# A change to a kernel

A Trainium2 kernel in raw Bass for eight cores. Each change is traced through the code before it is run; then its result is given, and at the end why.

## The inputs

From the reference program:

~~~python
D_MODEL = 1024
BATCH = 32
SEQ = 256
DEPTH = 1
DEC_BATCH = 4
DEC_SEQ = 1024
GRID_W = 64
RET_HEADS = 4
RET_DK = D_MODEL // 8
RET_DV = D_MODEL // 8
RET_QK = RET_HEADS * RET_DK
RET_WIDTH = RET_HEADS * RET_DV
RET_CHUNK = 128
HY_WIDTH = D_MODEL // 2
HY_ORDER = 2
HY_EMB_BANDS = 16
HY_EMB = 1 + 2 * HY_EMB_BANDS
HY_FILTER_HIDDEN = 64
HY_FAST_DECAY = 0.3
HY_SLOW_DECAY = 1.5
HY_TARGET = 1e-2
SHORT_CONV = 3
D_FF = -(-8 * D_MODEL // (3 * 256)) * 256
N_IN = 2 * RET_QK + 2 * RET_WIDTH + 3 * HY_WIDTH + 2 * D_MODEL
N_MOD = 6
EPS = 1e-6
def setup_inputs(seed: int = 0) -> dict:
    key = jax.random.key(seed)
    ks = jax.random.split(key, 32)
    f32 = jnp.float32
    def nrm(k, shape, scale):
        return jax.random.normal(k, shape, f32) * scale
    st_shape = (DEC_BATCH, DEPTH, RET_HEADS, RET_DK, RET_DV)
    decay_init = jnp.log(2.0 ** (5.0 + jnp.arange(RET_HEADS, dtype=f32)) - 1.0)
    return {
        'x_prompt': nrm(ks[0], (BATCH, SEQ, D_MODEL), 1.0),
        'x_sample': nrm(ks[1], (DEC_BATCH, DEC_SEQ, D_MODEL), 1.0),
        'state_ret_fwd': nrm(ks[2], st_shape, 0.5),
        'state_ret_bwd': nrm(ks[3], st_shape, 0.5),
        'c': nrm(ks[4], (DEC_BATCH, D_MODEL), 1.0),
        'c_ctx': nrm(ks[5], (D_MODEL,), 1.0),
        'norm1_g': 1.0 + nrm(ks[6], (DEPTH, D_MODEL), 0.02),
        'norm2_g': 1.0 + nrm(ks[7], (DEPTH, D_MODEL), 0.02),
        'w_ada': nrm(ks[8], (DEPTH, D_MODEL, N_MOD * D_MODEL), 0.3 * D_MODEL ** -0.5),
        'b_ada': nrm(ks[9], (DEPTH, N_MOD * D_MODEL), 0.02),
        'w_in': nrm(ks[10], (DEPTH, D_MODEL, N_IN), D_MODEL ** -0.5),
        'ret_decay_fwd': decay_init[None] + nrm(ks[11], (DEPTH, RET_HEADS), 0.1),
        'ret_decay_bwd': decay_init[None] + nrm(ks[12], (DEPTH, RET_HEADS), 0.1),
        'hy_conv_w': nrm(ks[13], (DEPTH, SHORT_CONV, 3 * HY_WIDTH), SHORT_CONV ** -0.5),
        'hy_conv_b': nrm(ks[14], (DEPTH, 3 * HY_WIDTH), 0.02),
        'hy_pos_w1': nrm(ks[15], (DEPTH, HY_EMB, HY_FILTER_HIDDEN), HY_EMB ** -0.5),
        'hy_pos_b1': nrm(ks[16], (DEPTH, HY_FILTER_HIDDEN), 0.1),
        'hy_pos_w2': nrm(ks[17], (DEPTH, HY_FILTER_HIDDEN, HY_FILTER_HIDDEN), HY_FILTER_HIDDEN ** -0.5),
        'hy_pos_b2': nrm(ks[18], (DEPTH, HY_FILTER_HIDDEN), 0.1),
        'hy_pos_w3': nrm(ks[19], (DEPTH, HY_FILTER_HIDDEN, HY_ORDER * 2 * HY_WIDTH), HY_FILTER_HIDDEN ** -0.5),
        'hy_sin_freq': 1.0 + nrm(ks[20], (DEPTH, HY_FILTER_HIDDEN), 0.1),
        'hy_bias': nrm(ks[21], (DEPTH, HY_ORDER, HY_WIDTH), 0.1),
        'w_ret_o': nrm(ks[22], (DEPTH, RET_WIDTH, D_MODEL), RET_WIDTH ** -0.5),
        'w_hy_o': nrm(ks[23], (DEPTH, HY_WIDTH, D_MODEL), HY_WIDTH ** -0.5),
        'w_out': nrm(ks[24], (DEPTH, D_MODEL, D_MODEL), D_MODEL ** -0.5),
        'w_ffn_in': nrm(ks[25], (DEPTH, D_MODEL, 2 * D_FF), D_MODEL ** -0.5),
        'w_ffn_out': nrm(ks[26], (DEPTH, D_FF, D_MODEL), D_FF ** -0.5),
        'final_g': 1.0 + nrm(ks[27], (D_MODEL,), 0.02),
    }
~~~

## The kernel

This version passes the check below. Parts that the changes do not touch are left out, as marked.

~~~python
import math
from contextlib import ExitStack
import ml_dtypes
import numpy as np
import concourse.bass as bass
import concourse.mybir as mybir
from concourse.bass_utils import run_bass_kernel_spmd
F32 = mybir.dt.float32
BF16 = mybir.dt.bfloat16
AF = mybir.ActivationFunctionType
ALU = mybir.AluOpType
D = 1024
# ... lines 13 to 22 left out
        self.sem, self.known, self.at, self.n = sem, known, {}, 0
# ... lines 24 to 29 left out
class Banks:
    def __init__(self, tiles, steps, known):
        self.tiles, self.steps, self.known = tiles, steps, known
        self.of, self.latest, self.before, self.done, self.turn = {}, {}, {}, {}, {}
    def take(self, *name, ring):
        n = self.turn.get(ring, 0)
        self.turn[ring] = n + 1
        bank = ring[n % len(ring)]
        assert name not in self.of, name
        self.of[name] = bank
        self.before[name] = self.latest.get(bank)
        self.latest[bank] = name
        return self.tiles[bank][:, :]
    def __getitem__(self, name):
        return self.tiles[self.of[name if isinstance(name, tuple) else (name,)]][:, :]
    def free(self, *name):
        engine, value = self.known.get(self.before[name], ("pe", 0))
        return self.steps[engine].sem, value
    def emptied(self, engine, *name):
        self.done[name] = (engine, self.steps[engine].n)
def spread(dense, side, upto=None):
    out, n = [], 0
    for i, stage in enumerate(dense):
        out.append(stage)
        while n < len(side) * min(i + 1, upto or len(dense)) // (upto or len(dense)):
            out.append(side[n])
            n += 1
    return out
# ... lines 58 to 63 stand in the diff
MODS = [(1024, 512), (1536, 512), (0, 512), (512, 512)] + [(2048 + 256 * i, 256) for i in range(16)]
CSET = [("c0", 0), ("c0", 1), ("c1", 0), ("c1", 1)]
# ... lines 66 to 78 left out
def stage_order():
    o = [("z", 1, 0), ("z", 1, 1), ("z", 2, 0), ("z", 1, 2), ("z", 2, 1), ("z", 2, 2), ("decay",), ("win", 0), ("win", 1)]
    for i in range(12):
        if i < 10:
            o += [("eo", i, 0), ("eo", i, 1)]
        if 1 <= i < 11:
# ... lines 85 to 121 stand in the diff
            out.append(("fwd", order, j))
            if j % 2:
                out.append(("prod", order, j // 2))
# ... lines 125 to 127 left out
        for ch in range(13):
# ... lines 129 to 183 left out
def lay_out(known):
# ... lines 185 to 204 left out
    SM = es.enter_context(nc.sbuf_tensor("sm", [128, NSM], F32))
# ... lines 206 to 212 left out
    class Loads:
        def __init__(self, name):
            self.sem, self.n, self.name = sem("d_" + name), 0, name
        def __call__(self, *name):
            self.n += 16
            load_at[(self.name,) + name] = self.n
        def __getitem__(self, name):
            return known["dma"][(self.name,) + (name if isinstance(name, tuple) else (name,))] if known["dma"] else 0
    P = Steps(sem("pe_done"), known["pe"])
    A = Steps(sem("act_done"), known["act"])
    V = Steps(sem("dve_done"), known["dve"])
    G = Steps(sem("pool_done"), known["pool"])
    B = Banks(PSB, {"pe": P, "act": A, "dve": V, "pool": G}, known["banks"])
    ALL = tuple(range(8)); LOW = (0, 1, 2, 3); HIGH = (4, 5, 6, 7)
# ... lines 227 to 229 left out
    def fl(off, *shape):
        ap = R[:, off:off + 2 * math.prod(shape)].bitcast(F32)
        return ap.rearrange("p (a b) -> p a b", a=shape[0]) if len(shape) == 2 else ap
# ... lines 233 to 235 left out
    n1g = SM[:, 26:34]; n2g = SM[:, 34:42]; fgc = SM[:, 42:50]
# ... lines 237 to 240 left out
    A1 = SM[:, 352:368].rearrange("p (a b) -> p a b", a=8)
# ... lines 242 to 252 left out
    IDENT = bf(0, 128); NIDENT = bf(128, 128); HALF = bf(256, 128); NHALF = bf(384, 128)
    ONESF = fl(512, 128); ONESB = bf(768, 128); SCB = bf(896, 8, 2)
# ... lines 255 to 262 left out
    DIAG = bf(79360, 36, 128)
# ... lines 264 to 287 left out
    BSB = {("c", 0): [fl(11776, 512), fl(12800, 512)], ("c", 1): [fl(11776, 512), fl(12800, 512)], ("s", 0): [fl(11776, 512), fl(12800, 512)],
           ("s", 1): [fl(54784, 512), fl(55808, 512)]}
    MX = [bf(19968 + 512 * i, 512) for i in range(4)]
    ZT = fl(79360, 1280)[0:33, :]; PW1 = fl(81920, 64)[0:33, :]; PW2 = fl(82048, 128)[0:64, :]
    WA = [bf(11776, 8, 512), bf(15872, 8, 512), bf(38400, 8, 512), bf(42496, 8, 512)] + [bf((42496, 44544, 24064)[i % 3], 8, 256) for i in range(16)]
    XT = {"own": fl(92160, 8, 512), "oth": fl(83968, 8, 512), "c0": fl(92160, 8, 512), "c1": fl(46592, 8, 512)}
# ... lines 294 to 300 stand in the diff
    S0 = [fl(102400, 4, 128), fl(103424, 4, 128)]
    QB0 = {"own": 69120, "c0": 83968, "c1": 92160}
# ... lines 303 to 323 left out
    F2U = [(U1 + 4 * 1024, 2), (U1 + 48 * 1024, 2), (U1 + 37 * 1024, 1), (U1 + 10 * 1024, 8), (U2 + 6 * 1024, 9)]
    WF2 = [bf(off + 1024 * i, 1024) for off, n in F2U for i in range(n)]
# ... lines 326 to 332 stand in the diff
    L_tf = Loads("tf"); L_ti = Loads("ti"); L_tc = Loads("tc"); L_rc = Loads("rc")
    L_wk = Loads("wk"); L_wv = Loads("wv"); L_wq = Loads("wq"); L_wg = Loads("wg"); L_s0 = [Loads("s0%d" % i) for i in range(2)]
    L_gr = [Loads("gr%d" % i) for i in range(2)]; L_gh = [Loads("gh%d" % i) for i in range(2)]; L_wro = Loads("wro"); L_who = Loads("who"); L_wo = Loads("wo")
    L_ns = [Loads("ns%d" % i) for i in range(4)]
# ... lines 337 to 340 left out
    def tensor_program(pe):
        def z(layer, b):
            w = ZW[b]
            ps = B.take("z", layer, b, ring=LOW)
            pe.wait_ge(*B.free("z", layer, b))
            if layer == 1:
# ... lines 347 to 352 stand in the diff
        def eo(i, o):
            for s, rhs in ((0, PWE), (1, PWO)):
                ps = B.take("eo", i, o, s, ring=LOW)
                pe.wait_ge(*B.free("eo", i, o, s))
                if o == 0 and s == 0:
                    pe.wait_ge(V.sem, V["mask"])
                pe.matmul(ps, lhsT=H2T[:, i * 128:(i + 1) * 128], rhs=rhs[:, o, :], start=True, stop=True).then_inc(P.sem, 1); P("eo", i, o, s)
        def norm(i, o):
            f, n = LAGS[i]
            nT = 2 if f == "c" else 8
            if n == 0:
                B.take("norm", f, o, ring=({("c", 0): 4, ("c", 1): 5, ("s", 0): 6, ("s", 1): 7}[f, o],))
                pe.wait_ge(*B.free("norm", f, o))
            pe.wait_ge(V.sem, V["mx", i, o])
            pe.matmul(B["norm", f, o][0:1, :], lhsT=ONESB[:, 0:1], rhs=MX[(2 * i + o) % 4], start=n == 0, stop=n == nT - 1).then_inc(P.sem, 1); P("norm", i, o)
        def sums(f, o):
            ps = B.take("rn", f, o, ring=LOW)
            pe.wait_ge(*B.free("rn", f, o))
            pe.wait_ge(A.sem, A["srow", f, o])
            for cc in range(4):
                ins = pe.matmul(ps[:, cc:cc + 1], lhsT=SROW[o][0:1, cc * 128:(cc + 1) * 128], rhs=ONESF[0:1, 0:1], start=True, stop=True)
            ins.then_inc(P.sem, 1); P("rn", f, o)
        def ada(i):
# ... lines 376 to 384 left out
            ins.then_inc(P.sem, 1); P("ada", i)
        def kd(o, f, b):
# ... lines 387 to 389 left out
            for q in (1, 3, 0, 2):
                ps = B.take("kd", o, f, b, q, ring=ALL)
                pe.wait_ge(*B.free("kd", o, f, b, q))
                if q == 1:
                    if f == "c":
                        pe.wait_ge(L_ftc.sem, L_ftc["all"])
                        pe.wait_ge(V.sem, V["eo", 1, o, 1])
                    else:
                        pe.wait_ge(L_fts[b % 2].sem, L_fts[b % 2][o, b])
                        if b == 0:
                            pe.wait_ge(V.sem, V["eo", 9, o, 1])
# ... lines 401 to 403 left out
                if q == 0:
                    pe.wait_ge(G.sem, G["lo", f, o])
# ... lines 406 to 439 stand in the diff
            if t in ("own", "oth"):
                u3 = u.rearrange("p (s t) -> p s t", s=8); p3 = py.rearrange("p (s t) -> p s t", s=8)
                before, after = (tap[0], tap[2]) if t == "own" else (tap[2], tap[0])
                pe.matmul(p3[:, :, 1:64], lhsT=before, rhs=u3[:, :, 0:63], start=False, stop=False)
# ... lines 444 to 452 left out
            ins.then_inc(P.sem, 1); P("cv", t, ch)
# ... lines 454 to 458 left out
        def tr(name, ch, sign):
            ps = B.take(name, ch, ring=ALL)
            pe.wait_ge(*B.free(name, ch))
            pe.wait_ge(A.sem, A["cv", "oth", ch])
            for b in range(4):
                sl = slice(b * 128, (b + 1) * 128)
                ins = folded(ps[:, sl], CV["own", ch % 2][:, sl], CV["oth", ch % 2][:, sl], ch, sign)
            ins.then_inc(P.sem, 1); P(name, ch)
        def trc(t, ch):
            ps = B.take("trc", t, ch, ring=ALL)
            pe.wait_ge(*B.free("trc", t, ch))
            pe.wait_ge(A.sem, A["cv", t, ch])
# ... lines 471 to 474 left out
            ins.then_inc(P.sem, 1); P("trc", t, ch)
        def fwd(order, j):
# ... lines 477 to 482 left out
                        pe.wait_ge(L_tf.sem, L_tf["all"])
                        pe.wait_ge(A.sem, A["trp", 3])
                        pe.wait_ge(V.sem, V["trm", 3])
# ... lines 486 to 491 left out
                ins.then_inc(P.sem, 1); P("fwd", order, j, s)
# ... lines 493 to 498 left out
                    pe.wait_ge(L_ti.sem, L_ti["all"])
# ... lines 500 to 516 left out
        def cfwd(order, s):
            t, i = CSET[s]
            if order == 0 and s == 0:
                pe.wait_ge(L_tc.sem, L_tc["all"])
# ... lines 521 to 525 left out
                        pe.wait_ge(A.sem, A["trc", t, 3]) if order == 0 else pe.wait_ge(V.sem, V["cz1", s])
                    q = {(0, 0): 0, (1, 0): 2, (0, 1): 3, (1, 1): 1}[j, pm]
                    pe.matmul(ps, lhsT=TC[:, q * 128:(q + 1) * 128], rhs=PMC[t][:, (q // 2) * 2 + i, :], start=True, stop=True).then_inc(P.sem, 1); P("cfwd", order, s, j, pm)
# ... lines 529 to 564 left out
                pe.wait_ge(L_wk.sem, L_wk["all"])
                pe.wait_ge(L_wv.sem, L_wv["all"])
# ... lines 567 to 579 left out
                pe.wait_ge(L_wq.sem, L_wq["all"])
# ... lines 581 to 587 left out
                pe.wait_ge(L_wg.sem, L_wg["all"])
# ... lines 589 to 607 left out
            product4(ps, KD[KSLOT["own", d, c]], VT[t], c, t, True, True).then_inc(P.sem, 1); P("kv", t, d, c)
# ... lines 609 to 660 left out
                pe.wait_ge(L_gr[oc // 4].sem, L_gr[oc // 4]["all"])
                pe.wait_ge(L_gh[oc // 4].sem, L_gh[oc // 4]["all"])
# ... lines 663 to 672 left out
                    pe.wait_ge(L_wro.sem, L_wro["all"])
                    pe.wait_ge(L_who.sem, L_who["all"])
# ... lines 675 to 689 left out
                    pe.wait_ge(L_wo.sem, L_wo["all"])
# ... lines 691 to 704 left out
                    pe.wait_ge(L_f1[i][cb].sem, L_f1[i][cb]["all"])
# ... lines 706 to 710 left out
        def f2(t, oc):
            ps = B.take("f2", t, oc, ring=LOW)
            pe.wait_ge(*B.free("f2", t, oc))
# ... lines 714 to 716 left out
                    pe.wait_ge(L_f2.sem, L_f2["all"])
            for k in range(22):
# ... lines 719 to 725 stand in the diff
        for stage, *args in ORDER:
            if stage in stages:
                stages[stage](*args)
    def scalar_program(act):
# ... lines 730 to 744 left out
        def decay():
# ... lines 746 to 748 left out
            act.activation(out=SM[:, 200:208], in_=SM[:, 192:200], func=AF.Ln, bias=ONESF[:, 0:1], scale=1.0).then_inc(A.sem, 1); A("dec1")
            act.wait_ge(V.sem, V["ke"])
            act.activation(out=SM[:, 472:528], in_=SM[:, 416:472], func=AF.Exp).then_inc(A.sem, 1); A("kx")
        def win(i):
            if i == 0:
                act.wait_ge(L_dlt.sem, L_dlt["all"])
            if i >= 2:
                act.wait_ge(V.sem, V["eo", i - 2, 1, 1])
            act.activation(out=WINB[i % 2], in_=DLT, func=AF.Exp, scale=tdc[:, i:i + 1]).then_inc(A.sem, 1); A("win", i)
        def eo(i, o):
            n = 2 * i + o
            for s in range(2):
                act.wait_ge(V.sem, V["eo", i, o, s])
# ... lines 762 to 768 stand in the diff
                act.wait_ge(P.sem, P["rn", "c", o])
            act.copy(out=SROW[o][0:1, :], in_=B["norm", f, o][0:1, :]).then_inc(A.sem, 1); A("srow", f, o)
            B.emptied("act", "norm", f, o)
        def kd(o, f, b):
            before = {("c", 0): None, ("c", 1): (0, "c", 0)}.get((f, o), (o, "s", b - 1) if b else {0: (1, "c", 0), 1: None}[o])
            for i, q in enumerate((1, 3)):
                act.wait_ge(P.sem, P["kd", o, f, b, q])
                if before:
                    act.wait_ge(V.sem, V["kd", before[0], before[1], before[2], 1 if q == 1 else 3])
                elif f == "c":
                    act.wait_ge(V.sem, V["mx", 9, 1])
                act.copy(out=BSB[f, o][i], in_=B["kd", o, f, b, q]).then_inc(A.sem, 1); A("kd", o, f, b, q)
                B.emptied("act", "kd", o, f, b, q)
        def sq(t, k):
            if k == 0:
# ... lines 784 to 790 stand in the diff
                    act.wait_ge(P.sem, P["ada", 1])
            elif k >= 2:
                act.wait_ge(V.sem, V["sq", t, max(1, k - 2)])
            elif t == "c1":
                act.wait_ge(V.sem, V["sq", "c0", 7])
            else:
                act.wait_ge(P.sem, P["kd", 0, "s", 3, 2])
# ... lines 798 to 804 stand in the diff
            act.activation(out=rs, in_=rs, func=AF.Exp, scale=-0.5).then_inc(A.sem, 1); A(name, t)
# ... lines 806 to 813 stand in the diff
            if k == 0 and t == "own":
                act.wait_ge(V.sem, V["mx", 9, 1])
            act.activation(out=HT[t][:, k, :], in_=XT[t][:, k, :], func=AF.Identity, bias=colm[:, k, GROUP[t]:GROUP[t] + 1], scale=1.0).then_inc(A.sem, 1); A("h", t, k)
        def hu(t, ch):
# ... lines 818 to 825 stand in the diff
            l = 1 if t in ("own", "oth") else 0
            act.wait_ge(P.sem, P["cv", t, ch])
            if ch < 8:
                if ch >= 2:
# ... lines 830 to 836 stand in the diff
                scale, bias = 1.0, cbt[:, ch:ch + 1]
            else:
                row = 2 * l + (ch >= 8)
                scale, bias = CSC[:, row, ch % 4:ch % 4 + 1], CSC[:, row, 4 + ch % 4:5 + ch % 4]
            act.activation(out=out, in_=B["cv", t, ch], func=AF.Identity, bias=bias, scale=scale).then_inc(A.sem, 1); A("cv", t, ch)
            B.emptied("act", "cv", t, ch)
        def trp(ch):
            act.wait_ge(P.sem, P["trp", ch])
            dst = PM[0] if ch < 4 else HPM[0]
            act.copy(out=dst[:, :, (ch % 4) * 128:(ch % 4 + 1) * 128], in_=heads(B["trp", ch])).then_inc(A.sem, 1); A("trp", ch)
            B.emptied("act", "trp", ch)
        def trc(t, ch):
            act.wait_ge(P.sem, P["trc", t, ch])
# ... lines 850 to 852 left out
            act.copy(out=dst[:, :, (ch % 4) * 128:(ch % 4 + 1) * 128], in_=heads(B["trc", t, ch])).then_inc(A.sem, 1); A("trc", t, ch)
            B.emptied("act", "trc", t, ch)
        def fwd(order, j):
            for s in range(2):
                act.wait_ge(P.sem, P["fwd", order, j, s])
                act.copy(out=UPM[s][:, j, :], in_=B["fwd", order, j, s]).then_inc(A.sem, 1); A("fwd", order, j, s)
                B.emptied("act", "fwd", order, j, s)
        def cfwd(order, s):
            for j in range(2):
                for pm in range(2):
                    act.wait_ge(P.sem, P["cfwd", order, s, j, pm])
                    act.copy(out=CU[s][pm][:, j, :], in_=B["cfwd", order, s, j, pm]).then_inc(A.sem, 1); A("cfwd", order, s, j, pm)
# ... lines 865 to 869 left out
                    act.wait_ge(L_rc.sem, L_rc["all"])
# ... lines 871 to 940 left out
        def h2(t, k):
            act.wait_ge(V.sem, V["h2", t, k])
            act.activation(out=HT[t][:, k, :], in_=X1[:, k, :], func=AF.Identity, bias=colm[:, 24 + k, GROUP[t]:GROUP[t] + 1], scale=1.0).then_inc(A.sem, 1); A("h2", t, k)
# ... lines 944 to 950 left out
        table("silu_and_others")
# ... lines 952 to 958 stand in the diff
        for stage, *args in ORDER:
            if stage in stages:
                stages[stage](*args)
    def vector_program(v):
        def z(layer, b):
# ... lines 964 to 967 left out
            v.tensor_scalar(out=MLU[0:n, 0:w], in0=B["z", layer, b][0:n, 0:w], scalar1=(pb1 if layer == 1 else pb2)[0:n, :], scalar2=pfq[0:n, :], op0=ALU.add, op1=ALU.mult).then_inc(V.sem, 1); V("zu", layer, b)
# ... lines 969 to 981 left out
                v.wait_ge(L_pw3.sem, L_pw3["all"])
                v.tensor_scalar(out=PWO.rearrange("p a b -> p (a b)"), in0=PWE.rearrange("p a b -> p (a b)"), scalar1=sgn, scalar2=None, op0=ALU.mult).then_inc(V.sem, 1); V("mask")
        def decay():
# ... lines 985 to 1000 left out
        def eo(i, o):
            if o == 0:
                v.wait_ge(A.sem, A["win", i])
            for s in range(2):
                v.wait_ge(P.sem, P["eo", i, o, s])
                v.tensor_tensor(out=EO[o][2 * i + s], in0=B["eo", i, o, s], in1=WINB[i % 2], op=ALU.mult).then_inc(V.sem, 1); V("eo", i, o, s)
                B.emptied("dve", "eo", i, o, s)
        def mx(i, o):
# ... lines 1009 to 1011 left out
                v.wait_ge(P.sem, P["norm", (n - 4) // 2, n % 2])
            v.tensor_tensor(out=MX[n % 4], in0=ABE[(n % 2) * 2], in1=ABE[(n % 2) * 2 + 1], op=ALU.max).then_inc(V.sem, 1); V("mx", i, o)
        def sums(f, o):
            row = (2 if f == "s" else 0) + o
            rn = RNC[:, row, :]
            v.wait_ge(P.sem, P["rn", f, o])
            v.reciprocal(out=rn, in_=B["rn", f, o][:, 0:4]).then_inc(V.sem, 1); V("rn0", f, o)
            B.emptied("dve", "rn", f, o)
            v.wait_ge(V.sem, V["rn0", f, o])
            v.tensor_scalar(out=CSC[:, row, 0:4], in0=rn, scalar1=0.5 if o else 1.0, scalar2=None, op0=ALU.mult).then_inc(V.sem, 1); V("csc0", f, o)
            v.wait_ge(V.sem, V["csc0", f, o])
            v.tensor_tensor(out=CSC[:, row, 4:8], in0=CSC[:, row, 0:4], in1=cbt[:, 4 + 4 * o:8 + 4 * o], op=ALU.mult).then_inc(V.sem, 1); V("csc", f, o)
        def ada(i):
            j0, n = MODS[i][0] // 128, MODS[i][1] // 128
            v.wait_ge(P.sem, P["ada", i])
            v.tensor_tensor(out=colm[:, j0:j0 + n, :], in0=B["ada", i][:, 0:2 * n].rearrange("p (a b) -> p a b", a=n),
                            in1=bcol[:, j0:j0 + n].unsqueeze(2).to_broadcast([128, n, 2]), op=ALU.add).then_inc(V.sem, 1); V("ada", i)
            B.emptied("dve", "ada", i)
        def scales(name, dst, src, norm, gain):
            v.wait_ge(V.sem, V["ada", gain])
            v.tensor_scalar(out=dst, in0=colm[:, src:src + 8, :], scalar1=1.0, scalar2=None, op0=ALU.add).then_inc(V.sem, 1); V(name, 0)
            v.wait_ge(V.sem, V[name, 0])
            v.tensor_tensor(out=dst, in0=dst, in1=norm.unsqueeze(2).to_broadcast([128, 8, 2]), op=ALU.mult).then_inc(V.sem, 1); V(name)
        def mod2():
            scales("a2", A2, 32, n2g, 19)
            v.tensor_scalar(out=G1, in0=colm[:, 16:24, :], scalar1=0.5, scalar2=None, op0=ALU.mult).then_inc(V.sem, 1); V("g1")
        def kd(o, f, b):
# ... lines 1039 to 1041 left out
                v.wait_ge(P.sem, P["ada", 3])
# ... lines 1043 to 1045 left out
            v.wait_ge(A.sem, A["kd", o, f, b, 1])
            v.wait_ge(P.sem, P["kd", o, f, b, 0])
            if f == "s":
                v.tensor_tensor(out=c, in0=a, in1=bs, op=ALU.add).then_inc(V.sem, 1); V("kd", o, f, b, 0)
                v.tensor_tensor(out=cb, in0=a, in1=bs, op=ALU.subtract).then_inc(V.sem, 1); V("kd", o, f, b, 1)
            else:
                v.scalar_tensor_tensor(out=KCX[o][0][:, 0, :], in0=bs, scalar=sgn, in1=a, op0=ALU.mult, op1=ALU.add).then_inc(V.sem, 1); V("kd", o, f, b, 0)
                v.scalar_tensor_tensor(out=KCX[o][0][:, 1, :], in0=bs, scalar=nsgn, in1=a, op0=ALU.mult, op1=ALU.add).then_inc(V.sem, 1); V("kd", o, f, b, 1)
            B.emptied("dve", "kd", o, f, b, 0)
            v.wait_ge(A.sem, A["kd", o, f, b, 3])
            v.wait_ge(P.sem, P["kd", o, f, b, 2])
            if f == "s":
                v.tensor_tensor(out=s, in0=ap, in1=bp, op=ALU.add).then_inc(V.sem, 1); V("kd", o, f, b, 2)
                v.tensor_tensor(out=sb, in0=bp, in1=ap, op=ALU.subtract).then_inc(V.sem, 1); V("kd", o, f, b, 3)
            else:
# ... lines 1061 to 1081 stand in the diff
                v.wait_ge(A.sem, A["rms", t])
                if GROUP[t]:
                    v.wait_ge(V.sem, V["a1"])
            x = XT[t][:, k, :]
            v.scalar_tensor_tensor(out=x, in0=x, scalar=A1[:, k, GROUP[t]:GROUP[t] + 1], in1=NRS[t], op0=ALU.mult, op1=ALU.mult).then_inc(V.sem, 1); V("hx", t, k)
        def hu(t, ch):
            if t != "oth":
                return
            v.wait_ge(P.sem, P["hu", t, ch])
            if ch >= 2:
                v.wait_ge(P.sem, P["cv", t, ch - 2])
            v.tensor_copy(out=UB[t, ch % 2], in_=B["hu", t, ch]).then_inc(V.sem, 1); V("u", t, ch)
            B.emptied("dve", "hu", t, ch)
        def trm(ch):
            v.wait_ge(P.sem, P["trm", ch])
            dst = PM[1] if ch < 4 else HPM[1]
            v.tensor_copy(out=dst[:, :, (ch % 4) * 128:(ch % 4 + 1) * 128], in_=heads(B["trm", ch])).then_inc(V.sem, 1); V("trm", ch)
# ... lines 1099 to 1111 left out
        def prod(order, g):
            sl = slice(2 * g, 2 * g + 2)
            flat = lambda ap: ap[:, sl, :].rearrange("p a b -> p (a b)")
            v.wait_ge(A.sem, A["fwd", order, 2 * g + 1, 1])
            before = ("prod", order, g - 1) if g else (("z1", 3) if order else None)
# ... lines 1117 to 1133 left out
            v.tensor_tensor(out=Z2["own"][:, cc, :], in0=B["inv2", cc], in1=Z2["own"][:, cc, :], op=ALU.mult).then_inc(V.sem, 1); V("z2", cc)
            B.emptied("dve", "inv2", cc)
        def cprod(order, s):
            flat = lambda ap: ap.rearrange("p a b -> p (a b)")
            v.wait_ge(A.sem, A["cfwd", order, s, 1, 1])
            before = ("cprod", order, s - 1) if s else (("cz1", 0) if order else ("prod", 1, 3))
# ... lines 1140 to 1181 left out
                v.wait_ge(L_s0[i].sem, L_s0[i]["all"])
# ... lines 1183 to 1202 left out
            decayed(KD[KSLOT["own", d, c]], B["turn", t, c], 0 if d == "f" else 1).then_inc(V.sem, 1); V("kdec", t, d, c)
# ... lines 1204 to 1230 left out
        def att(t, c):
# ... lines 1232 to 1234 left out
            before = (t, c - 2) if c >= 2 else {"own": None, "c0": ("own", 2 + c), "c1": ("c0", 2 + c)}[t]
# ... lines 1236 to 1244 left out
        def o_(t, c):
            ps = heads(B["o", t, c])
            v.wait_ge(P.sem, P["o", t, c])
            before = (t, c - 1) if c else {"own": None, "c0": ("own", 3), "c1": ("c0", 3)}[t]
# ... lines 1249 to 1322 left out
                    v.wait_ge(L_y[{"c0": "own", "c1": "c0"}[t]].sem, L_y[{"c0": "own", "c1": "c0"}[t]][7])
# ... lines 1324 to 1328 left out
        v.memset(ONESF, 1.0).then_inc(V.sem, 1); V("onesf")
        v.memset(EPSC, EPS).then_inc(V.sem, 1); V("eps")
        v.memset(ONESB, 1.0).then_inc(V.sem, 1); V("ones")
        v.wait_ge(L_cst.sem, L_cst["all"])
        v.tensor_scalar(out=pfq, in0=pfr, scalar1=1.0 / (2.0 * math.pi), scalar2=None, op0=ALU.mult).then_inc(V.sem, 1); V("pfq")
        v.wait_ge(A.sem, A["scf"])
# ... lines 1335 to 1341 stand in the diff
            if stage in stages:
                stages[stage](*args)
    def gpsimd_program(pool):
        def weights(src, c0, w):
            return src[:, c0:c0 + w].rearrange("(k p) n -> p k n", p=128)
        def sums(f, o):
            pool.wait_ge(A.sem, A["srow", f, o])
            if f == "s":
                pool.wait_ge(G.sem, G["lo", "c", o])
            hi, lo = HILO[f, o][0:1, 0, :], HILO[f, o][0:1, 1, :]
            b = BSR[o][0:1, :]
            pool.tensor_tensor(out=b, in0=SROW[o][0:1, :], in1=HYB[0:1, o * 512:(o + 1) * 512], op=ALU.mult).then_inc(G.sem, 1); G("bsr", f, o)
            pool.wait_ge(G.sem, G["bsr", f, o])
# ... lines 1355 to 1360 stand in the diff
        for i in range(4):
# ... lines 1362 to 1368 stand in the diff
        pool.wait_ge(V.sem, V["prod", 0, 3])
        for i in range(4, 20):
            if i == 6:
                pool.wait_ge(P.sem, P["kd", 1, "s", 3, 2])
            if i >= 7:
                pool.wait_ge(P.sem, P["ada", i - 3])
            pool.dma_start(out=WA[i], in_=weights(wada_d, *MODS[i])).then_inc(mod_load(i).sem, 16); mod_load(i)(i)
        pool.wait_ge(P.sem, P["hu", "c1", 11])
        pool.dma_start(out=WK, in_=weights(win_d, 512, 512)).then_inc(L_wk.sem, 16); L_wk("all")
        pool.dma_start(out=WV, in_=weights(win_d, 1024, 512)).then_inc(L_wv.sem, 16); L_wv("all")
        pool.wait_ge(V.sem, V["prod", 1, 3])
        pool.dma_start(out=WQ, in_=weights(win_d, 0, 512)).then_inc(L_wq.sem, 16); L_wq("all")
        pool.dma_start(out=WG, in_=weights(win_d, 1536, 512)).then_inc(L_wg.sem, 16); L_wg("all")
        pool.wait_ge(V.sem, V["cprod", 1, 3])
        pool.wait_ge(V.sem, V["dm", 3, 1])
        pool.dma_start(out=WRO, in_=wro_d.rearrange("(k p) n -> p k n", p=128)).then_inc(L_wro.sem, 16); L_wro("all")
# ... lines 1385 to 1422 left out
    def sync_program(sp):
        def xt(t):
            sp.dma_start(out=XT[t], in_=xT_d[:, TOK[t]:TOK[t] + 512].rearrange("(k p) n -> p k n", p=128)).then_inc(L_x[t].sem, 16); L_x[t]("all")
        def spectra(o, b):
# ... lines 1427 to 1434 stand in the diff
        sp.dma_start(out=FTC, in_=ftc_d).then_inc(L_ftc.sem, 16); L_ftc("all")
        xt("own")
        xt("oth")
        spectra(0, 0)
        spectra(0, 1)
        for b in (2, 3):
            sp.wait_ge(P.sem, P["kd", 0, "s", b - 2, 2])
            spectra(0, b)
        sp.wait_ge(A.sem, A["h", "own", 7])
        xt("c0")
        sp.wait_ge(P.sem, P["kd", 0, "s", 3, 2])
# ... lines 1446 to 1451 stand in the diff
        spectra(1, 1)
        for b in (2, 3):
            sp.wait_ge(P.sem, P["kd", 1, "s", b - 2, 2])
            spectra(1, b)
        sp.wait_ge(P.sem, P["kd", 1, "s", 3, 2])
        sp.dma_start(out=TI, in_=ti_d).then_inc(L_ti.sem, 16); L_ti("all")
        sp.dma_start(out=TC, in_=tc_d).then_inc(L_tc.sem, 16); L_tc("all")
        sp.wait_ge(V.sem, V["kd", 1, "s", 3, 3])
        sp.dma_start(out=RC, in_=rc_d.rearrange("p (a b) -> p a b", a=6)).then_inc(L_rc.sem, 16); L_rc("all")
        sp.wait_ge(P.sem, P["cv", "c1", 11])
        sp.wait_ge(P.sem, P["trc", "c1", 7])
# ... lines 1463 to 1476 left out
        def sums(t):
            for oc in range(8):
                sp.wait_ge(V.sem, V["x1", t, oc])
                sp.dma_start(out=x1s[oc * 128:(oc + 1) * 128, OUT[t]:OUT[t] + 512], in_=X1[:, oc, :]).then_inc(L_x1[t].sem, 16); L_x1[t](oc)
# ... lines 1481 to 1547 left out
def _wave_tables(L, base, sign):
# ... lines 1549 to 1551 left out
    fwd, inv = [], []
# ... lines 1553 to 1558 left out
def _sample_tables(hh):
    base = np.arange(512) if hh == 0 else 511 - np.arange(512)
    fwd, inv = _wave_tables(1024, base, 1 if hh == 0 else -1)
# ... lines 1562 to 1564 left out
def _prompt_tables():
    fwd, inv = _wave_tables(256, np.arange(128), 1)
# ... lines 1567 to 1582 left out
def kernel(x_prompt, x_sample, state_ret_fwd, state_ret_bwd, c, c_ctx,
# ... lines 1584 to 1612 left out
    for i in range(8):
# ... lines 1614 to 1623 left out
        cst = np.zeros((128, 256), np.float32)
# ... lines 1625 to 1636 left out
~~~

## The check

Each version is built for the chip and then run in the instruction-level simulator with its race detector on. The run must end, and the outputs must be finite and agree with the reference within bounds. A version can fail by a data race, a semaphore race, a deadlock, NaN or inf, wrong values, a read of memory that it has not written, or a refusal by the build. The simulator fills memory that was never written with NaN and refuses most reads of bytes that still belong to an earlier tile.

## Change 1, to the kernel above

~~~diff
--- before.py
+++ after.py
@@ -58,6 +58,8 @@
 LAGS = [("c", 0), ("c", 1)] + [("s", n) for n in range(8)]
 SPEC = {0: (0, 6), 1: (1, 7), 2: (4, 2), 3: (5, 3)}
 SETS = ("own", "oth", "c0", "c1")
+PARTS = {"own": (8, 9, 10, 11, 0, 1, 2, 3, 4, 5, 6, 7), "oth": tuple(range(8)), "c0": tuple(range(12)), "c1": tuple(range(12))}
+TWO_BEFORE = {(t, ch): PARTS[t][i - 2] for t in SETS for i, ch in enumerate(PARTS[t]) if i >= 2}
 TOK = {"own": 0, "oth": 512, "c0": 1024, "c1": 1536}
 OUT = {"own": 1024, "c0": 0, "c1": 512}
 GROUP = {"own": 1, "oth": 1, "c0": 0, "c1": 0}
@@ -85,37 +87,40 @@
             o += [("mx", i - 1, 0), ("mx", i - 1, 1)]
         if i >= 2:
             o += [("norm", i - 2, 0), ("norm", i - 2, 1)]
-        if i == 3:
+        if i == 2:
+            o.append(("diag",))
+        if i == 4:
+            o += [("srow", "c", 0), ("srow", "c", 1)]
+        if i == 5:
             o += [("sums", "c", 0), ("sums", "c", 1)]
         if i < 8:
             o.append(("win", i + 2))
         if 5 <= i < 9:
             o += [("sq", "own", 2 * i - 10), ("sq", "own", 2 * i - 9)]
         if 6 <= i < 10:
-            o += [("ss", "own", 2 * i - 12), ("ss", "own", 2 * i - 11)]
-    o += [("ada", 0), ("ada", 1), ("ada", 2), ("ada", 3), ("mod1",), ("rms", "own"), ("sums", "s", 0), ("sums", "s", 1)]
-    for k in range(4):
-        o += [("h", "own", 2 * k), ("h", "own", 2 * k + 1), ("sq", "oth", k)]
-    o += [("kd", 0, "c", 0), ("kd", 1, "c", 0)]
-    for k in range(4):
-        o += [("ss", "oth", k), ("sq", "oth", k + 4)]
-    o += [("kd", 0, "s", 0)] + [("ss", "oth", k) for k in range(4, 8)] + [("rms", "oth"), ("kd", 0, "s", 1)] + [("h", "oth", k) for k in range(8)] + [("diag",), ("kd", 0, "s", 2), ("kd", 0, "s", 3)]
-    side = {2: [("sq", "c0", k) for k in range(2)], 3: [("sq", "c0", k) for k in range(2, 5)], 4: [("sq", "c0", k) for k in range(5, 8)],
-            5: [("rms", "c0")] + [("h", "c0", k) for k in range(3)], 6: [("h", "c0", k) for k in range(3, 8)],
-            7: [("sq", "c1", k) for k in range(3)], 8: [("sq", "c1", k) for k in range(3, 8)], 9: [("rms", "c1"), ("h", "c1", 0)],
-            10: [("h", "c1", k) for k in range(1, 5)], 11: [("h", "c1", k) for k in range(5, 8)]}
-    for ch in range(13):
-        if ch < 12:
+            o.append(("ada", i - 6))
+    o += [("mod1",), ("rms", "own"), ("srow", "s", 0), ("srow", "s", 1)]
+    for k in range(8):
+        o += [("h", "own", k), ("sq", "oth", k)]
+    o += [("sums", "s", 0), ("sums", "s", 1), ("kd", 0, "s", 0), ("kd", 0, "s", 1)]
+    side = {1: [("rms", "oth")] + [("h", "oth", k) for k in range(4)], 2: [("h", "oth", k) for k in range(4, 8)], 3: [("kd", 0, "s", 2)], 4: [("kd", 0, "s", 3)],
+            5: [("kd", 0, "c", 0), ("sq", "c0", 0), ("sq", "c0", 1)], 6: [("kd", 1, "c", 0)] + [("sq", "c0", k) for k in range(2, 5)],
+            7: [("sq", "c0", k) for k in range(5, 8)], 8: [("rms", "c0")] + [("h", "c0", k) for k in range(3)],
+            9: [("h", "c0", k) for k in range(3, 8)] + [("sq", "c1", k) for k in range(2)], 10: [("sq", "c1", k) for k in range(2, 6)],
+            11: [("sq", "c1", k) for k in range(6, 8)] + [("rms", "c1"), ("h", "c1", 0), ("h", "c1", 1)], 12: [("h", "c1", k) for k in range(2, 8)]}
+    for p in range(14):
+        ch = PARTS["own"][p] if p < 12 else None
+        if p < 12:
             o.append(("hu", "own", ch))
-        if ch > 0:
-            o.append(("cv", "own", ch - 1))
-        if ch < 8:
+        if 0 < p <= 12:
+            o.append(("cv", "own", PARTS["own"][p - 1]))
+        if 4 <= p < 12:
             o.append(("hu", "oth", ch))
-        if 0 < ch <= 8:
-            o.append(("cv", "oth", ch - 1))
-        if 1 < ch <= 9:
-            o += [("trp", ch - 2), ("trm", ch - 2)]
-        o += side.get(ch, [])
+        if 4 < p <= 12:
+            o.append(("cv", "oth", PARTS["own"][p - 1]))
+        if p > 5:
+            o += [("trp", p - 6), ("trm", p - 6)]
+        o += side.get(p, [])
     def forward(order):
         out = []
         for j in range(8):
@@ -294,7 +299,7 @@
     NSQ = {"own": [fl(56832 + 1024 * i, 512) for i in range(4)], "oth": [fl(14848 + 1024 * i, 512) for i in range(4)],
            "c0": [fl(54784, 512), fl(55808, 512)], "c1": [fl(54784, 512), fl(55808, 512)]}
     NRS = {"own": fl(10752, 512), "oth": fl(13824, 512), "c0": fl(23040, 512), "c1": fl(24064, 512)}
-    NAC = fl(22016, 512)
+    NAC = {"own": fl(79360, 512), "oth": fl(18944, 512), "c0": fl(22016, 512), "c1": fl(22016, 512)}
     RC = fl(54784, 6, 128); DTA = fl(56320, 128); DTB = fl(56576, 128)
     WQ = bf(46592, 8, 512); WG = bf(50688, 8, 512); WK = bf(26112, 8, 512); WV = bf(30208, 8, 512)
     KO = bf(83968, 4, 512); VO = bf(86016, 4, 512)
@@ -326,7 +331,7 @@
     UT = bf(U1 + 26 * 1024, 22, 512)
     SA = [fl(1024, 512), fl(2048, 512)]
     X2 = fl(3584, 8, 512)
-    L_cst = Loads("cst"); L_idn = Loads("idn"); L_mlp = Loads("mlp"); L_hyb = Loads("hyb"); L_dlt = Loads("dlt"); L_pw3 = Loads("pw3")
+    L_cst = Loads("cst"); L_idn = Loads("idn"); L_mlp = Loads("mlp"); L_pw2 = Loads("pw2"); L_hyb = Loads("hyb"); L_dlt = Loads("dlt"); L_pw3 = Loads("pw3")
     L_ftc = Loads("ftc"); L_fts = [Loads("fts%d" % i) for i in range(2)]
     L_wa = [Loads("wa%d" % i) for i in range(4)] + [Loads("wb%d" % i) for i in range(3)]
     L_whu = Loads("whu"); L_x = {t: Loads("x_" + t) for t in SETS}
@@ -347,6 +352,7 @@
                 pe.wait_ge(L_mlp.sem, L_mlp["all"])
                 pe.matmul(ps[0:64, 0:w], lhsT=PW1, rhs=ZT[:, b * 512:b * 512 + w], start=True, stop=True).then_inc(P.sem, 1)
             else:
+                pe.wait_ge(L_pw2.sem, L_pw2["all"])
                 pe.wait_ge(A.sem, A["z", 1, b])
                 pe.matmul(ps[:, 0:w], lhsT=PW2, rhs=H1[b % 2][0:64, 0:w], start=True, stop=True).then_inc(P.sem, 1)
             P("z", layer, b)
@@ -406,34 +412,30 @@
                     pe.matmul(ps, lhsT=ONESB[0:1, :], rhs=HILO[f, o][0:1, 0, :], start=False, stop=False)
                     ins = pe.matmul(ps, lhsT=ONESB[0:1, :], rhs=HILO[f, o][0:1, 1, :], start=False, stop=True)
                 ins.then_inc(P.sem, 1); P("kd", o, f, b, q)
-        def ss(t, k):
-            if k == 0:
-                B.take("rms", t, ring={"own": (4,), "oth": (5,)}[t])
-                pe.wait_ge(*B.free("rms", t))
-            pe.wait_ge(A.sem, A["sq", t, k])
-            pe.matmul(B["rms", t], lhsT=ONESF, rhs=NSQ[t][k % 4], start=k == 0, stop=k == 7).then_inc(P.sem, 1); P("ss", t, k)
         def rms(t):
-            if t in ("own", "oth"):
-                return
-            ps = B.take("rms", t, ring=ALL)
+            ps = B.take("rms", t, ring=ALL if GROUP[t] == 0 else LOW)
             pe.wait_ge(*B.free("rms", t))
-            pe.wait_ge(V.sem, V["sq", t, 7])
-            pe.matmul(ps, lhsT=ONESF, rhs=NAC, start=True, stop=True).then_inc(P.sem, 1); P("rms", t)
+            if GROUP[t]:
+                pe.wait_ge(G.sem, G["sq", t, 7])
+            else:
+                pe.wait_ge(V.sem, V["sq", t, 7])
+            pe.matmul(ps, lhsT=ONESF, rhs=NAC[t], start=True, stop=True).then_inc(P.sem, 1); P("rms", t)
         def hu(t, ch):
             ps = B.take("hu", t, ch, ring=ALL)
             pe.wait_ge(*B.free("hu", t, ch))
-            if ch == 0:
+            if t == "own" and ch == 8:
                 pe.wait_ge(L_whu.sem, L_whu["all"])
-                pe.wait_ge(A.sem, A["h", t, 7])
             for k in range(8):
+                if ch == PARTS[t][0]:
+                    pe.wait_ge(A.sem, A["h", t, k])
                 ins = pe.matmul(ps, lhsT=WHU[:, k, ch * 128:(ch + 1) * 128], rhs=HT[t][:, k, :], start=k == 0, stop=k == 7)
             ins.then_inc(P.sem, 1); P("hu", t, ch)
         def cv(t, ch):
             u = UB[t, ch % 2]
             py = B.take("cv", t, ch, ring=ALL)
             pe.wait_ge(*B.free("cv", t, ch))
-            if ch == 0 and t == "own":
-                pe.wait_ge(V.sem, V["diag", 35])
+            if ch == 8 and t == "own":
+                pe.wait_ge(G.sem, G["diag", 35])
             pe.wait_ge(V.sem, V["u", t, ch]) if t == "oth" else pe.wait_ge(A.sem, A["u", t, ch])
             tap = [DIAG[:, ch * 3 + j, :] for j in range(3)]
             pe.matmul(py, lhsT=tap[1], rhs=u, start=True, stop=False)
@@ -719,7 +721,7 @@
                 ins = pe.matmul(ps, lhsT=WF2[k][:, oc * 128:(oc + 1) * 128], rhs=UT[:, k, :], start=k == 0, stop=k == 21)
             ins.then_inc(P.sem, 1); P("f2", t, oc)
         pe.wait_ge(V.sem, V["ones"])
-        stages = dict(z=z, eo=eo, ss=ss, norm=norm, sums=sums, ada=ada, kd=kd, rms=rms, hu=hu, cv=cv, trp=lambda ch: tr("trp", ch, 1), trm=lambda ch: tr("trm", ch, -1),
+        stages = dict(z=z, eo=eo, norm=norm, sums=sums, ada=ada, kd=kd, rms=rms, hu=hu, cv=cv, trp=lambda ch: tr("trp", ch, 1), trm=lambda ch: tr("trm", ch, -1),
                       trc=trc, fwd=fwd, inv1=inv1, inv2=inv2, cfwd=cfwd, cinv1=cinv1, cinv2=cinv2, kvo=kvo, so=so, q=q_, k=k_, v=v_, sg=sg,
                       turn=turn, kv=kv, cstate=cstate, att=att, o=o_, got=got, gate=gate, y=y, wo=wo,
                       rms2=lambda t: total("rms2", t), rmsf=lambda t: total("rmsf", t), fa=fa, f2=f2)
@@ -762,7 +764,7 @@
                 if n >= 2 and s == 0:
                     act.wait_ge(V.sem, V["mx", (n - 2) // 2, n % 2])
                 act.activation(out=ABE[(n % 2) * 2 + s], in_=EO[o][2 * i + s], func=AF.Abs).then_inc(A.sem, 1); A("abs", i, o, s)
-        def sums(f, o):
+        def srow(f, o):
             act.wait_ge(P.sem, P["norm", 1 if f == "c" else 9, o])
             if f == "s":
                 act.wait_ge(G.sem, G["bsr", "c", o])
@@ -784,7 +786,7 @@
                 act.wait_ge(L_x[t].sem, L_x[t]["all"])
             if t in ("own", "oth"):
                 if k >= 4:
-                    act.wait_ge(P.sem, P["ss", t, k - 4])
+                    act.wait_ge(G.sem, G["sq", t, max(1, k - 4)])
                 elif t == "own" and k == 0:
                     act.wait_ge(V.sem, V["mask"])
                 elif k == 0:
@@ -798,7 +800,7 @@
             act.activation(out=NSQ[t][k % len(NSQ[t])], in_=XT[t][:, k, :], func=AF.Square).then_inc(A.sem, 1); A("sq", t, k)
         def root(name, t, ps, rs):
             table("natural_log_exp_and_others")
-            act.wait_ge(P.sem, P[("ss", t, 7) if (name, t) in (("rms", "own"), ("rms", "oth")) else (name, t)])
+            act.wait_ge(P.sem, P[name, t])
             act.activation(out=rs, in_=ps, func=AF.Ln, bias=EPSC, scale=1.0 / D).then_inc(A.sem, 1); A("ln", name, t)
             B.emptied("act", name, t)
             act.wait_ge(A.sem, A["ln", name, t])
@@ -806,8 +808,6 @@
         def rms(t):
             if t == "own":
                 act.wait_ge(V.sem, V["eo", 9, 1, 1])
-            elif t == "oth":
-                act.wait_ge(P.sem, P["ada", 3])
             root("rms", t, B["rms", t], NRS[t])
         def h(t, k):
             act.wait_ge(V.sem, V["hx", t, k])
@@ -818,8 +818,8 @@
             if t == "oth":
                 return
             act.wait_ge(P.sem, P["hu", t, ch])
-            if ch >= 2:
-                act.wait_ge(P.sem, P["cv", t, ch - 2])
+            if (t, ch) in TWO_BEFORE:
+                act.wait_ge(P.sem, P["cv", t, TWO_BEFORE[t, ch]])
             act.copy(out=UB[t, ch % 2], in_=B["hu", t, ch]).then_inc(A.sem, 1); A("u", t, ch)
             B.emptied("act", "hu", t, ch)
         def cv(t, ch):
@@ -830,7 +830,10 @@
                     act.wait_ge(P.sem, P["trc", t, ch - 2] if l == 0 else P["trm", ch - 2])
                 out = CV[t, ch % 2]
             else:
-                if ch == 8 and t == "c0":
+                if ch == 8 and t == "own":
+                    act.wait_ge(V.sem, V["csc", "s", 1])
+                    act.wait_ge(P.sem, P["norm", 9, 1])
+                elif ch == 8 and t == "c0":
                     act.wait_ge(P.sem, P["kd", 1, "s", 3, 2])
                 out = Z2[t][:, ch - 8, :]
             if ch < 4:
@@ -952,7 +955,7 @@
         act.wait_ge(L_cst.sem, L_cst["all"])
         act.activation(out=SM[:, 176:192], in_=cond, func=AF.Silu).then_inc(A.sem, 1); A("scf")
         act.wait_ge(V.sem, V["ones"])
-        stages = dict(z=z, decay=decay, win=win, eo=eo, sums=sums, kd=kd, sq=sq, rms=rms, h=h, hu=hu, cv=cv, trp=trp, trc=trc, fwd=fwd, cfwd=cfwd,
+        stages = dict(z=z, decay=decay, win=win, eo=eo, srow=srow, kd=kd, sq=sq, rms=rms, h=h, hu=hu, cv=cv, trp=trp, trc=trc, fwd=fwd, cfwd=cfwd,
                       tables=tables, kvo=kvo, so=so, q=proj("q", QT), k=proj("k", KT), v=proj("v", VT), sg=proj("sg", SG, AF.Silu), kv=kv, cstate=cstate,
                       rstd=rstd, on=on, gate=gate, wo=lambda t, oc: square("x1", t, X1, oc), rms2=lambda t: root("rms2", t, B["rms2", t], RS2), h2=h2, fa=fa,
                       f2=lambda t, oc: square("x2", t, X2, oc), rmsf=lambda t: root("rmsf", t, B["rmsf", t], RS2))
@@ -1061,21 +1064,16 @@
                 v.scalar_tensor_tensor(out=KCX[o][1][:, 0, :], in0=ap, scalar=sgn, in1=bp, op0=ALU.mult, op1=ALU.add).then_inc(V.sem, 1); V("kd", o, f, b, 2)
                 v.scalar_tensor_tensor(out=KCX[o][1][:, 1, :], in0=ap, scalar=nsgn, in1=bp, op0=ALU.mult, op1=ALU.add).then_inc(V.sem, 1); V("kd", o, f, b, 3)
             B.emptied("dve", "kd", o, f, b, 2)
-        def diag():
-            v.wait_ge(L_idn.sem, L_idn["all"])
-            for ch in range(12):
-                for j in range(3):
-                    v.tensor_scalar(out=DIAG[:, ch * 3 + j, :], in0=IDENT, scalar1=cwt[:, ch, j:j + 1], scalar2=None, op0=ALU.mult).then_inc(V.sem, 1); V("diag", ch * 3 + j)
         def sq(t, k):
             if k == 0 or t in ("own", "oth"):
                 return
             v.wait_ge(A.sem, A["sq", t, k])
             if k == 1:
                 v.wait_ge(P.sem, P["rms", "c0"] if t == "c1" else P["kd", 0, "s", 3, 2])
-                v.tensor_tensor(out=NAC, in0=NSQ[t][0], in1=NSQ[t][1], op=ALU.add).then_inc(V.sem, 1)
+                v.tensor_tensor(out=NAC[t], in0=NSQ[t][0], in1=NSQ[t][1], op=ALU.add).then_inc(V.sem, 1)
             else:
                 v.wait_ge(V.sem, V["sq", t, k - 1])
-                v.tensor_tensor(out=NAC, in0=NAC, in1=NSQ[t][k % 2], op=ALU.add).then_inc(V.sem, 1)
+                v.tensor_tensor(out=NAC[t], in0=NAC[t], in1=NSQ[t][k % 2], op=ALU.add).then_inc(V.sem, 1)
             V("sq", t, k)
         def h(t, k):
             if k == 0:
@@ -1335,7 +1333,7 @@
         v.tensor_copy(out=SCB, in_=SM[:, 176:192].rearrange("p (g k) -> p k g", g=2)).then_inc(V.sem, 1); V("scb")
         v.tensor_scalar(out=nsgn, in0=sgn, scalar1=-1.0, scalar2=None, op0=ALU.mult).then_inc(V.sem, 1); V("nsgn")
         v.wait_ge(V.sem, V["nsgn"])
-        stages = dict(z=z, decay=decay, eo=eo, mx=mx, sums=sums, ada=ada, mod1=lambda: scales("a1", A1, 8, n1g, 3), mod2=mod2, kd=kd, diag=diag, sq=sq, h=h, hu=hu, trm=trm,
+        stages = dict(z=z, decay=decay, eo=eo, mx=mx, sums=sums, ada=ada, mod1=lambda: scales("a1", A1, 8, n1g, 3), mod2=mod2, kd=kd, sq=sq, h=h, hu=hu, trm=trm,
                       prod=prod, inv1=inv1, inv2=inv2, cprod=cprod, cinv1=cinv1, cinv2=cinv2, tables=tables, kvo=kvo, so=so, kdec=kdec, cdec=cdec, kv=kv,
                       att=att, o=o_, rstd=rstd, got=got, y=y, wo=wo, h2=h2, fa=fa, f2=f2, yf=yf)
         for stage, *args in ORDER:
@@ -1355,6 +1353,22 @@
             pool.tensor_copy(out=hi, in_=b).then_inc(G.sem, 1); G("hi", f, o)
             pool.wait_ge(G.sem, G["hi", f, o])
             pool.tensor_tensor(out=lo, in0=b, in1=hi, op=ALU.subtract).then_inc(G.sem, 1); G("lo", f, o)
+        def diag():
+            pool.wait_ge(L_idn.sem, L_idn["all"])
+            pool.wait_ge(P.sem, P["z", 2, 2])
+            for ch in range(12):
+                for j in range(3):
+                    pool.tensor_scalar(out=DIAG[:, ch * 3 + j, :], in0=IDENT, scalar1=cwt[:, ch, j:j + 1], scalar2=None, op0=ALU.mult).then_inc(G.sem, 1); G("diag", ch * 3 + j)
+        def sq(t, k):
+            if k == 0 or GROUP[t] == 0:
+                return
+            pool.wait_ge(A.sem, A["sq", t, k])
+            if k == 1:
+                pool.tensor_tensor(out=NAC[t], in0=NSQ[t][0], in1=NSQ[t][1], op=ALU.add).then_inc(G.sem, 1)
+            else:
+                pool.wait_ge(G.sem, G["sq", t, k - 1])
+                pool.tensor_tensor(out=NAC[t], in0=NAC[t], in1=NSQ[t][k % 4], op=ALU.add).then_inc(G.sem, 1)
+            G("sq", t, k)
         for o in range(2):
             pool.dma_start(out=PWE[0:64, o, :], in_=pw3_d[:, o * 1024:o * 1024 + 512]).then_inc(L_pw3.sem, 16); L_pw3(o, 0)
             pool.dma_start(out=PWE[64:128, o, :], in_=pw3_d[:, o * 1024 + 512:o * 1024 + 1024]).then_inc(L_pw3.sem, 16); L_pw3("all" if o else o)
@@ -1362,7 +1376,7 @@
             pool.dma_start(out=WA[i], in_=weights(wada_d, *MODS[i])).then_inc(L_wa[i].sem, 16); L_wa[i](i)
         pool.dma_start(out=WHU, in_=weights(win_d, 2048, 1536)).then_inc(L_whu.sem, 16); L_whu("all")
         pool.wait_ge(L_hyb.sem, L_hyb["all"])
-        stages = dict(sums=sums)
+        stages = dict(sums=sums, diag=diag, sq=sq)
         for stage, *args in ORDER:
             if stage in stages:
                 stages[stage](*args)
@@ -1427,8 +1441,8 @@
             sp.dma_start(out=FTS[b % 2], in_=fts_d[b]).then_inc(L_fts[b % 2].sem, 16); L_fts[b % 2](o, b)
         sp.dma_start(out=SM[:, 0:256], in_=cst_d).then_inc(L_cst.sem, 16); L_cst("all")
         sp.dma_start(out=ZT, in_=zT_d).then_inc(L_mlp.sem, 16); L_mlp(0)
-        sp.dma_start(out=PW1, in_=pw1_d).then_inc(L_mlp.sem, 16); L_mlp(1)
-        sp.dma_start(out=PW2, in_=pw2_d).then_inc(L_mlp.sem, 16); L_mlp("all")
+        sp.dma_start(out=PW1, in_=pw1_d).then_inc(L_mlp.sem, 16); L_mlp("all")
+        sp.dma_start(out=PW2, in_=pw2_d).then_inc(L_pw2.sem, 16); L_pw2("all")
         sp.dma_start(out=DLT, in_=dlt_d[0, :].partition_broadcast(128)).then_inc(L_dlt.sem, 16); L_dlt("all")
         sp.dma_start(out=bf(0, 512), in_=ident_d).then_inc(L_idn.sem, 16); L_idn("all")
         sp.dma_start(out=HYB[0:1, :], in_=hyb_d).then_inc(L_hyb.sem, 16); L_hyb("all")
@@ -1446,6 +1460,7 @@
         xt("c1")
         sp.wait_ge(G.sem, G["lo", "s", 1])
         sp.wait_ge(P.sem, P["rn", "s", 1])
+        sp.wait_ge(P.sem, P["kd", 1, "c", 0, 0])
         sp.dma_start(out=TF, in_=tf_d).then_inc(L_tf.sem, 16); L_tf("all")
         sp.wait_ge(V.sem, V["hx", "c1", 7])
         spectra(1, 0)
~~~

### Trace

1. Hunks in order.
   - PARTS and TWO_BEFORE: chunk order per set; "own" starts at 8.
   - stage_order: diag at i==2, srow at 4, "sums c" at 5, ada at 6 to 9; "kd 0 s 0" and "kd 0 s 1" now come before "kd 0 c 0" and "kd 1 c 0", which move to side[5] and side[6]; `ss` goes.
   - NAC: a dict, own at 79360, oth at 18944, c0 and c1 at 22016.
   - L_pw2: PW2 gets its own semaphore.
   - PE: ss removed, rms reads NAC[t], hu waits for h chunk by chunk, cv waits G diag.
   - ACT: srow renamed, sq waits on G, root waits P[name, t], the ada 3 wait in rms oth is dropped, u uses TWO_BEFORE, cv gains waits at own ch 8.
   - DVE loses diag; Pool gains diag and sq.
   - SP: L_mlp and L_pw2 split; a wait on "kd 1 c 0 0" before TF.

2. PARTS. For own, entry i=2 is chunk 10 and TWO_BEFORE gives 8; i=4 is chunk 0 and gives 10; the last, i=11, is chunk 7 and gives 5. UB is indexed by ch % 2, and 0 and 10, 7 and 5 share parity. The UB reuse wait names the right cv. For oth the identity order keeps `P["cv", t, ch - 2]` on the Vector engine correct. Closed.

3. L_pw2. z layer 1 waits L_mlp "all", now after ZT and PW1, count 32. Layer 2 waits L_pw2 "all", count 16, before reading PW2. Each semaphore is waited at its full total. Closed.

4. Pool diag. `pool.wait_ge(P.sem, P["z", 2, 2])` precedes the writes to DIAG, 79360 to 83968 in bf16 units. ZT, PW1 and PW2 lie there, and ("z",2,2) is the last z stage in ORDER, so all their reads on PE are done. IDENT is covered by L_idn. The operands are SBUF only, legal for GpSimd, which cannot touch PSUM by the Trainium skill's PSUM page. For cwt, the z chain passes through the Vector engine after its L_cst wait, which supplies order if cwt sits in the constants block; its definition is left out.

5. NAC["own"]. `fl(79360, 512)` spans 79360 to 80384. Is that inside DIAG? DIAG entries 0 to 7 are 8 * 128 = 1024 units, exactly the same span. On Pool, diag runs at i==2 and sq own from i==5 on. Between them "sums c" waits `G["bsr", f, o]`, a count that includes all 36 diag increments, so the two writes are ordered. No race follows, but the taps of chunks 0 and 1, and two taps of chunk 2, are overwritten with fp32 sums of squares. Read as bf16, the low halves of those words are near-random bits, about 1 in 256 with exponent 255. cv own chunk 0 would multiply by NaN or inf, if execution reaches cv own chunk 0 at p=5.

6. Pool sq against ACT sq. ACT k=4 waits `G["sq", t, max(1, 0)]`, k=1, which reads slots 0 and 1; slot 0 is free. k=5 waits sq 1, k=6 waits sq 2, k=7 waits sq 3: each slot k-4 is read by then. Pool needs A sq 1 for its first add, earlier than ACT k=4. No cycle. Pool's preceding "sums c" wait needs A srow c, placed at i==4, whose norm(1) is issued on PE at i==3. It closes.

7. srow s waits `G["bsr", "c", o]`, written by Pool at i==5. PE rms own waits `G["sq", "own", 7]`; ACT supplies sq own 7 at i==8, before rms own. Then "sums s" on PE waits srow s, which precedes it on ACT. Order holds.

8. The kd move. ACT kd is unchanged: `before = {("c", 0): None, ("c", 1): (0, "c", 0)}.get((f, o), (o, "s", b - 1) if b else {0: (1, "c", 0), 1: None}[o])`. Arguments by hand for the new first stage, ("kd", 0, "s", 0): the key ("s", 0) is absent, b is 0, o is 0, so before = (1, "c", 0). The loop then executes `act.wait_ge(V.sem, V["kd", before[0], before[1], before[2], 1 if q == 1 else 3])`, which is V["kd", 1, "c", 0, 1] for q=1. In the old order kd 1 c 0 preceded kd 0 s 0. In the new one it is in side[6].

9. Can the Vector engine reach that count? Its program walks the same ORDER. At kd 0 s 0 it executes `v.wait_ge(A.sem, A["kd", o, f, b, 1])`, the increment of the ACT copy that follows the blocked wait. V.sem rises only with Vector instructions, and the Vector sequence to kd 1 c 0 must pass kd 0 s 0 first. The value in V["kd", 1, "c", 0, 1] is a running count that lies above every Vector increment issued before that stage. So ACT holds Vector and Vector holds ACT.

10. Could some other path release it? A.sem counts ACT instructions in the same manner, and later ACT work cannot run past the blocked wait. PE can issue kd 0 s matmuls, but produces no V increment. The cycle is independent of timing. DMA for FTS 0 and 1 is issued early by SP and does not matter.

11. Remaining points before that place. NAC["oth"], 18944 to 19968, begins where the four NSQ oth buffers end (14848 + 4096) and stops where MX starts. It lies in WA[1], 15872 to 19968; the sq oth k=0 branch waits P ada 1, so that weight was read. NRS oth at 13824 is in WA[0], read by ada 0 even earlier, which covers the dropped ada 3 wait. `root` with P["rms", t] matches the PE increment. The two kd stages need hold no bank that stops step 9's cycle from forming.

12. Weighing. The two faults found above stand: the DIAG overwrite, which needs cv own chunk 0 to show, and the wait cycle at kd 0 s 0, which precedes every hu and cv in ORDER. The cycle holds on every schedule and stops ACT and Vector before the corrupted taps are read. The forecast is a deadlock.

Verdict before the run: it deadlocks (chance of passing: 2 in 100).

### Result

The version deadlocked.

~~~text
DeadlockException: Deadlock detected!
simulate(): machine quiescent with 5 timeline(s) still parked — deadlock:
  Core 0: ACT waits for DVE, DVE waits for ACT.
  Core 0: ACT is stuck at I-6363 (EventSemaphore, just before kernel.py:782): dve_done (Sem102) is 130 and must be >= 165. DVE I-8000 (TensorTensor, kernel.py:1052) would add 1, but comes 2 instructions after I-7998, where DVE is stuck; 724 more instructions would add to it.
  Core 0: DVE is stuck at I-7998 (EventSemaphore, just before kernel.py:1052): act_done (Sem101) is 90 and must be >= 91. ACT I-6364 (TensorCopy, kernel.py:782) would add 1, but comes 1 instruction after I-6363, where ACT is stuck; 559 more instructions would add to it.
  Core 0: SP is stuck at I-9857 (EventSemaphore, just before kernel.py:1439): pe_done (Sem100) is 83 and must be >= 102. PE I-432 (Matmult, kernel.py:431) would add 1, but comes 17 instructions after I-415, where PE is stuck; 671 more instructions would add to it.
  Core 0: PE is stuck at I-415 (EventSemaphore, just before kernel.py:431): act_done (Sem101) is 90 and must be >= 91. ACT I-6364 (TensorCopy, kernel.py:782) would add 1, but comes 1 instruction after I-6363, where ACT is stuck; 559 more instructions would add to it.
  Core 0: PL is stuck at I-9763 (EventSemaphore, just before kernel.py:1389): dve_done (Sem102) is 130 and must be >= 232. DVE I-8000 (TensorTensor, kernel.py:1052) would add 1, but comes 2 instructions after I-7998, where DVE is stuck; 724 more instructions would add to it.
~~~

## Trying a fix

Steps 8 and 9 found it: ACT at line 782 sees dve_done 130, needs 165; DVE at 1052 sees act_done 90, needs 91. Both "c" stages must precede `("kd", 0, "s", 0)`, which also keeps BSB's reuse chain. Step 5's DIAG overwrite needs `diag` after PE reads NAC["own"].

~~~diff
--- before.py
+++ after.py
@@ -88,6 +88,4 @@
         if i >= 2:
             o += [("norm", i - 2, 0), ("norm", i - 2, 1)]
-        if i == 2:
-            o.append(("diag",))
         if i == 4:
             o += [("srow", "c", 0), ("srow", "c", 1)]
@@ -100,10 +98,10 @@
         if 6 <= i < 10:
             o.append(("ada", i - 6))
-    o += [("mod1",), ("rms", "own"), ("srow", "s", 0), ("srow", "s", 1)]
+    o += [("mod1",), ("rms", "own"), ("srow", "s", 0), ("srow", "s", 1), ("diag",)]
     for k in range(8):
         o += [("h", "own", k), ("sq", "oth", k)]
-    o += [("sums", "s", 0), ("sums", "s", 1), ("kd", 0, "s", 0), ("kd", 0, "s", 1)]
+    o += [("sums", "s", 0), ("sums", "s", 1), ("kd", 0, "c", 0), ("kd", 1, "c", 0), ("kd", 0, "s", 0), ("kd", 0, "s", 1)]
     side = {1: [("rms", "oth")] + [("h", "oth", k) for k in range(4)], 2: [("h", "oth", k) for k in range(4, 8)], 3: [("kd", 0, "s", 2)], 4: [("kd", 0, "s", 3)],
-            5: [("kd", 0, "c", 0), ("sq", "c0", 0), ("sq", "c0", 1)], 6: [("kd", 1, "c", 0)] + [("sq", "c0", k) for k in range(2, 5)],
+            5: [("sq", "c0", 0), ("sq", "c0", 1)], 6: [("sq", "c0", k) for k in range(2, 5)],
             7: [("sq", "c0", k) for k in range(5, 8)], 8: [("rms", "c0")] + [("h", "c0", k) for k in range(3)],
             9: [("h", "c0", k) for k in range(3, 8)] + [("sq", "c1", k) for k in range(2)], 10: [("sq", "c1", k) for k in range(2, 6)],
@@ -1356,5 +1354,5 @@
         def diag():
             pool.wait_ge(L_idn.sem, L_idn["all"])
-            pool.wait_ge(P.sem, P["z", 2, 2])
+            pool.wait_ge(P.sem, P["rms", "own"])
             for ch in range(12):
                 for j in range(3):
@@ -1365,4 +1363,5 @@
             pool.wait_ge(A.sem, A["sq", t, k])
             if k == 1:
+                pool.wait_ge(P.sem, P["z", 2, 2])
                 pool.tensor_tensor(out=NAC[t], in0=NSQ[t][0], in1=NSQ[t][1], op=ALU.add).then_inc(G.sem, 1)
             else:
~~~

Every printed wait of `kd` now names an earlier stage. Pool sums the own squares at 79360 after the z reads, PE reads them, and only then does `diag` write its taps, still before `cv own 8`. The new Pool wait on `P["rms", "own"]` closes no cycle, since PE needs only earlier Pool work. The remaining risk is a left-out buffer under the convolutions that now run before `kd 0 s 2` and `kd 0 s 3`. Chance of passing: 62 in 100.

The patched version passed the check.

The run confirms both moves together; neither was tested alone, and it was not run on a chip. The patch cures the cycle, giving up side[5] and side[6] for the "c" stages and `diag` at i==2. "must precede" is too strong: for the cycle, ACT's `before` map could change instead, and NAC["own"] could move instead of `diag`. SP's wait on `P["kd", 1, "c", 0, 0]` is now redundant after `P["kd", 0, "s", 3, 2]`.

## Why change 1 failed

An in-order engine must not wait on a count that the other engine can reach only after this engine's own later increment. The rule comes from the code: `before` in ACT's `kd` names the stage whose Vector reads free the `BSB` buffer, and that name is fixed by hand, while both engines walk ORDER.

In the passing kernel the map was safe because both "c" stages stood before kd 0 s 0.

A chip would hang as well: the Trainium skill's page on debugging hangs lists unsatisfiable semaphore waits as a cause.

The trace in hindsight. The forecast of the trace was right. Steps 8 and 9 decided it, from printed lines.

The message bears out step 10: PE did issue the matmul groups of the two sample stages. It then likely stopped at hu own 8, whose bank is freed by the same ACT copy that the Vector engine lacks.

Pool's wait is likely `V["prod", 0, 3]`, so its `diag` and `sq` stages were passed, which shows that the waits of steps 6 and 7 form no cycle. The `cwt` order in step 4 rested on a left-out definition.

The DIAG overwrite of step 5 stands in the failing version, but the deadlock came before any read of those taps, so no run shows its effect.

To carry over. When stages of a shared order list are moved, evaluate every hard-coded "previous user" wait in the new order, and check that the stage it names still comes earlier on the engine that must supply the count.
